# PSUM bank pools opened per phase (first FFN, mixing, second FFN), with the output projection spread over both bank tags

A Trainium2 kernel in Tile, reviewed for correctness before it was run.

## The reference

~~~python
import math
import jax, jax.numpy as jnp
from jax import lax
import numpy as np
D_MODEL = 2048
BATCH = 1
SEQ = 256
DEPTH = 1
DEC_BATCH = 8
DEC_SEQ = 1
PAST_LEN = 2048
PAGE_SIZE = 128
HEAD_DIM = 64
ATT_WIDTH = D_MODEL // 2
N_Q_HEADS = ATT_WIDTH // HEAD_DIM
N_KV_HEADS = 4
GQA_GROUP = N_Q_HEADS // N_KV_HEADS
KV_WIDTH = N_KV_HEADS * HEAD_DIM
RWKV_WIDTH = D_MODEL - ATT_WIDTH
RWKV_HEADS = RWKV_WIDTH // HEAD_DIM
WINDOW = 128
BLOCK = 128
N_BUCKETS = 32
MAX_DISTANCE = 128
DECAY_LORA = 64
AAA_LORA = 64
GATE_LORA = 128
D_FF = 5504
ATT_COLS = ATT_WIDTH + 2 * KV_WIDTH
SHIFT_COLS = 3 * RWKV_WIDTH + DECAY_LORA + AAA_LORA + GATE_LORA
IN_COLS = ATT_COLS + SHIFT_COLS
RMS_EPS = 1e-5
GN_EPS = 64e-5
FFN_RES = 0.5
kernel_name = "hymba_swa_sink_rwkv7_macaron_step"
def rmsnorm(x, g):
    xf = x.astype(jnp.float32)
    y = xf * lax.rsqrt(jnp.mean(xf * xf, axis=-1, keepdims=True) + RMS_EPS)
    return (y * g.astype(jnp.float32)).astype(x.dtype)
def swiglu(x, wg, wu, wd):
    return (jax.nn.silu(x @ wg) * (x @ wu)) @ wd
def t5_bucket(dist):
    n = jnp.maximum(dist, 0)
    max_exact = N_BUCKETS // 2
    nf = jnp.maximum(n, 1).astype(jnp.float32)
    large = max_exact + (jnp.log(nf / max_exact) / math.log(MAX_DISTANCE / max_exact)
                         * (N_BUCKETS - max_exact)).astype(jnp.int32)
    large = jnp.minimum(large, N_BUCKETS - 1)
    return jnp.where(n < max_exact, n, large)
def sink_attention(q, k, v, dist, valid, rel_bias, sinks):
    bias = rel_bias.astype(jnp.float32)[t5_bucket(dist)]
    bias = jnp.transpose(bias, (2, 0, 1)).reshape(N_KV_HEADS, GQA_GROUP, *dist.shape)
    s = jnp.einsum('...qhgd,...khd->...hgqk', q, k).astype(jnp.float32) * (HEAD_DIM ** -0.5) + bias
    s = jnp.where(valid[..., None, None, :, :], s, -jnp.inf)
    sink = sinks.astype(jnp.float32).reshape(N_KV_HEADS, GQA_GROUP)[:, :, None, None]
    m = jnp.maximum(jnp.max(s, axis=-1, keepdims=True), sink)
    p = jnp.exp(s - m)
    denom = jnp.sum(p, axis=-1, keepdims=True) + jnp.exp(sink - m)
    return jnp.einsum('...hgqk,...khd->...qhgd', (p / denom).astype(v.dtype), v)
def swa_prompt(q, k, v, rel_bias, sinks):
    B, S = q.shape[:2]
    nb = S // BLOCK
    qb = q.reshape(B, nb, BLOCK, N_KV_HEADS, GQA_GROUP, HEAD_DIM)
    pad = ((0, 0), (BLOCK, 0), (0, 0), (0, 0))
    kp = jnp.pad(k, pad).reshape(B, nb + 1, BLOCK, N_KV_HEADS, HEAD_DIM)
    vp = jnp.pad(v, pad).reshape(B, nb + 1, BLOCK, N_KV_HEADS, HEAD_DIM)
    kc = jnp.concatenate([kp[:, :-1], kp[:, 1:]], axis=2)
    vc = jnp.concatenate([vp[:, :-1], vp[:, 1:]], axis=2)
    qi = jnp.arange(BLOCK)[:, None]
    kj = jnp.arange(2 * BLOCK)[None, :]
    dist = BLOCK + qi - kj
    blk = jnp.arange(nb)[:, None, None]
    valid = (dist >= 0) & (dist <= WINDOW) & ((blk > 0) | (kj >= BLOCK))
    o = sink_attention(qb, kc, vc, dist, valid, rel_bias, sinks)
    L = min(WINDOW, S)
    return o.reshape(B, S, ATT_WIDTH), k[:, S - L:], v[:, S - L:]
def swa_decode(q, k, v, k_buf, v_buf, rel_bias, sinks):
    B, T = q.shape[:2]
    L = k_buf.shape[1]
    kc = jnp.concatenate([k_buf.astype(k.dtype), k], axis=1)
    vc = jnp.concatenate([v_buf.astype(v.dtype), v], axis=1)
    qi = jnp.arange(T)[:, None]
    kj = jnp.arange(L + T)[None, :]
    dist = L + qi - kj
    valid = (dist >= 0) & (dist <= WINDOW)
    o = sink_attention(q.reshape(B, T, N_KV_HEADS, GQA_GROUP, HEAD_DIM), kc, vc, dist, valid, rel_bias, sinks)
    return o.reshape(B, T, ATT_WIDTH), kc[:, -L:], vc[:, -L:]
def wkv_scan(S0, r, logw, k, v, kk, a):
    xs = tuple(jnp.swapaxes(t, 0, 1) for t in (r, logw, k, v, kk, a))
    def step(S, inp):
        r_t, lw_t, k_t, v_t, kk_t, a_t = inp
        sa = jnp.einsum('bhij,bhj->bhi', S, -kk_t)
        S = (S * jnp.exp(lw_t)[:, :, None, :] + sa[..., None] * (kk_t * a_t)[:, :, None, :]
             + v_t[..., None] * k_t[:, :, None, :])
        return S, jnp.einsum('bhij,bhj->bhi', S, r_t)
    S, ys = lax.scan(step, S0.astype(jnp.float32), xs)
    return S, jnp.swapaxes(ys, 0, 1)
def rwkv_time_mix(proj, shift0, wkv0, mu, w0, w2, a0, a2, g2, k_k, k_a, r_k, ln_w, ln_b):
    f32 = jnp.float32
    B, T = proj.shape[:2]
    prev = jnp.concatenate([shift0[:, None].astype(proj.dtype), proj[:, :-1]], axis=1)
    xm = (proj + mu * (prev - proj)).astype(f32)
    o1, o2, o3 = RWKV_WIDTH, 2 * RWKV_WIDTH, 3 * RWKV_WIDTH
    o4, o5 = o3 + DECAY_LORA, o3 + DECAY_LORA + AAA_LORA
    r, k, v = xm[..., :o1], xm[..., o1:o2], xm[..., o2:o3]
    wl, al, gl = xm[..., o3:o4], xm[..., o4:o5], xm[..., o5:]
    w = -jax.nn.softplus(-(w0.astype(f32) + jnp.tanh(wl) @ w2.astype(f32))) - 0.5
    logw = -jnp.exp(w)
    a = jax.nn.sigmoid(a0.astype(f32) + al @ a2.astype(f32))
    g = jax.nn.sigmoid(gl) @ g2.astype(f32)
    kk = k * k_k.astype(f32)
    k = k * (1.0 + (a - 1.0) * k_a.astype(f32))
    hs = lambda t: t.reshape(B, T, RWKV_HEADS, HEAD_DIM)
    r, logw, k, v, kk, a = hs(r), hs(logw), hs(k), hs(v), hs(kk), hs(a)
    kk = kk / jnp.maximum(jnp.sqrt(jnp.sum(kk * kk, axis=-1, keepdims=True)), 1e-12)
    S, y = wkv_scan(wkv0, r, logw, k, v, kk, a)
    mean = jnp.mean(y, axis=-1, keepdims=True)
    var = jnp.mean((y - mean) ** 2, axis=-1, keepdims=True)
    yn = ((y - mean) * lax.rsqrt(var + GN_EPS)).reshape(B, T, RWKV_WIDTH) * ln_w.astype(f32) + ln_b.astype(f32)
    bonus = jnp.sum(r * k * r_k.astype(f32), axis=-1, keepdims=True) * v
    out = (yn + bonus.reshape(B, T, RWKV_WIDTH)) * g
    return out, proj[:, -1], S
def trunk_layer(x, attend, shift0, wkv0, lp):
    (n1, f1g, f1u, f1d, nm, w_in, sinks, mu, w0, w2, a0, a2, g2,
     k_k, k_a, r_k, ln_w, ln_b, w_out, n2, f2g, f2u, f2d) = lp
    B, T = x.shape[:2]
    x = x + FFN_RES * swiglu(rmsnorm(x, n1), f1g, f1u, f1d)
    h = rmsnorm(x, nm)
    proj = h @ w_in
    q = proj[..., :ATT_WIDTH].reshape(B, T, N_Q_HEADS, HEAD_DIM)
    k = proj[..., ATT_WIDTH:ATT_WIDTH + KV_WIDTH].reshape(B, T, N_KV_HEADS, HEAD_DIM)
    v = proj[..., ATT_WIDTH + KV_WIDTH:ATT_COLS].reshape(B, T, N_KV_HEADS, HEAD_DIM)
    o_att, k_buf, v_buf = attend(q, k, v, sinks)
    o_rwkv, shift, S = rwkv_time_mix(proj[..., ATT_COLS:], shift0, wkv0, mu, w0, w2, a0, a2, g2,
                                     k_k, k_a, r_k, ln_w, ln_b)
    mixed = jnp.concatenate([o_att, o_rwkv.astype(o_att.dtype)], axis=-1)
    x = x + mixed @ w_out
    x = x + FFN_RES * swiglu(rmsnorm(x, n2), f2g, f2u, f2d)
    return x, k_buf, v_buf, S, shift
def setup_inputs(seed: int = 0) -> dict:
    key = jax.random.key(seed)
    ks = jax.random.split(key, 32)
    f32 = jnp.float32
    nrm = lambda k, shape, s: s * jax.random.normal(k, shape, f32)
    L_win = min(WINDOW, PAST_LEN)
    ramp = (jnp.arange(RWKV_WIDTH, dtype=f32) / (RWKV_WIDTH - 1)) ** 0.85
    return {
        "x_prompt": nrm(ks[0], (BATCH, SEQ, D_MODEL), 1.0),
        "x_sample": nrm(ks[1], (DEC_BATCH, DEC_SEQ, D_MODEL), 1.0),
        "cache_k": nrm(ks[2], (DEPTH, DEC_BATCH, L_win, N_KV_HEADS, HEAD_DIM), 1.0),
        "cache_v": nrm(ks[3], (DEPTH, DEC_BATCH, L_win, N_KV_HEADS, HEAD_DIM), 1.0),
        "state_wkv": nrm(ks[4], (DEPTH, DEC_BATCH, RWKV_HEADS, HEAD_DIM, HEAD_DIM), 0.5),
        "state_shift": nrm(ks[5], (DEPTH, DEC_BATCH, SHIFT_COLS), 1.0),
        "rel_bias": nrm(ks[6], (N_BUCKETS, N_Q_HEADS), 0.5),
        "ffn1_norm": 1.0 + nrm(ks[7], (DEPTH, D_MODEL), 0.02),
        "ffn1_w_gate": nrm(ks[8], (DEPTH, D_MODEL, D_FF), D_MODEL ** -0.5),
        "ffn1_w_up": nrm(ks[9], (DEPTH, D_MODEL, D_FF), D_MODEL ** -0.5),
        "ffn1_w_down": nrm(ks[10], (DEPTH, D_FF, D_MODEL), D_FF ** -0.5),
        "mix_norm": 1.0 + nrm(ks[11], (DEPTH, D_MODEL), 0.02),
        "w_in": nrm(ks[12], (DEPTH, D_MODEL, IN_COLS), D_MODEL ** -0.5),
        "attn_sinks": nrm(ks[13], (DEPTH, N_Q_HEADS), 0.5),
        "shift_mu": jax.random.uniform(ks[14], (DEPTH, SHIFT_COLS), f32),
        "decay_w0": -6.0 + 5.0 * ramp[None, :] + nrm(ks[15], (DEPTH, RWKV_WIDTH), 0.05),
        "decay_w2": nrm(ks[16], (DEPTH, DECAY_LORA, RWKV_WIDTH), 0.1 * DECAY_LORA ** -0.5),
        "aaa_a0": nrm(ks[17], (DEPTH, RWKV_WIDTH), 0.1),
        "aaa_a2": nrm(ks[18], (DEPTH, AAA_LORA, RWKV_WIDTH), AAA_LORA ** -0.5),
        "gate_g2": nrm(ks[19], (DEPTH, GATE_LORA, RWKV_WIDTH), GATE_LORA ** -0.5),
        "key_k": 0.85 + nrm(ks[20], (DEPTH, RWKV_WIDTH), 0.02),
        "key_a": 1.0 + nrm(ks[21], (DEPTH, RWKV_WIDTH), 0.02),
        "bonus_r_k": nrm(ks[22], (DEPTH, RWKV_HEADS, HEAD_DIM), 0.1),
        "ln_x_w": 1.0 + nrm(ks[23], (DEPTH, RWKV_WIDTH), 0.02),
        "ln_x_b": nrm(ks[24], (DEPTH, RWKV_WIDTH), 0.02),
        "w_out": nrm(ks[25], (DEPTH, D_MODEL, D_MODEL), D_MODEL ** -0.5),
        "ffn2_norm": 1.0 + nrm(ks[26], (DEPTH, D_MODEL), 0.02),
        "ffn2_w_gate": nrm(ks[27], (DEPTH, D_MODEL, D_FF), D_MODEL ** -0.5),
        "ffn2_w_up": nrm(ks[28], (DEPTH, D_MODEL, D_FF), D_MODEL ** -0.5),
        "ffn2_w_down": nrm(ks[29], (DEPTH, D_FF, D_MODEL), D_FF ** -0.5),
        "final_norm": 1.0 + nrm(ks[30], (D_MODEL,), 0.02),
    }
def reference(x_prompt, x_sample, cache_k, cache_v, state_wkv, state_shift, rel_bias,
              ffn1_norm, ffn1_w_gate, ffn1_w_up, ffn1_w_down, mix_norm, w_in, attn_sinks,
              shift_mu, decay_w0, decay_w2, aaa_a0, aaa_a2, gate_g2, key_k, key_a, bonus_r_k,
              ln_x_w, ln_x_b, w_out, ffn2_norm, ffn2_w_gate, ffn2_w_up, ffn2_w_down, final_norm):
    xp, xs = x_prompt, x_sample
    B = x_prompt.shape[0]
    kp_l, vp_l, sp_l, shp_l = [], [], [], []
    ks_l, vs_l, ss_l, shs_l = [], [], [], []
    for l in range(DEPTH):
        lp = (ffn1_norm[l], ffn1_w_gate[l], ffn1_w_up[l], ffn1_w_down[l], mix_norm[l], w_in[l],
              attn_sinks[l], shift_mu[l], decay_w0[l], decay_w2[l], aaa_a0[l], aaa_a2[l], gate_g2[l],
              key_k[l], key_a[l], bonus_r_k[l], ln_x_w[l], ln_x_b[l], w_out[l],
              ffn2_norm[l], ffn2_w_gate[l], ffn2_w_up[l], ffn2_w_down[l])
        shift0 = jnp.zeros((B, SHIFT_COLS), x_prompt.dtype)
        wkv0 = jnp.zeros((B, RWKV_HEADS, HEAD_DIM, HEAD_DIM), jnp.float32)
        xp, kp, vp, sp, shp = trunk_layer(
            xp, lambda q, k, v, s: swa_prompt(q, k, v, rel_bias, s), shift0, wkv0, lp)
        xs, kd, vd, sd, shd = trunk_layer(
            xs, lambda q, k, v, s, l=l: swa_decode(q, k, v, cache_k[l], cache_v[l], rel_bias, s),
            state_shift[l], state_wkv[l], lp)
        kp_l.append(kp); vp_l.append(vp); sp_l.append(sp); shp_l.append(shp)
        ks_l.append(kd); vs_l.append(vd); ss_l.append(sd); shs_l.append(shd)
    y_prompt = rmsnorm(xp, final_norm)
    y_sample = rmsnorm(xs, final_norm)
    new_k_prompt = jnp.stack(kp_l, 0)
    new_v_prompt = jnp.stack(vp_l, 0)
    new_wkv_prompt = jnp.stack(sp_l, 0)
    new_shift_prompt = jnp.stack(shp_l, 0)
    new_k_sample = jnp.stack(ks_l, 0)
    new_v_sample = jnp.stack(vs_l, 0)
    new_wkv_sample = jnp.stack(ss_l, 0)
    new_shift_sample = jnp.stack(shs_l, 0)
    return (y_prompt, y_sample, new_k_prompt, new_v_prompt, new_wkv_prompt, new_shift_prompt,
            new_k_sample, new_v_sample, new_wkv_sample, new_shift_sample)
_drawn_inputs = setup_inputs
def setup_inputs(seed=0):
    import zlib
    import numpy as np
    out = dict(_drawn_inputs(seed))
    spreads = {}
    factors = {'ffn1_norm': 4.411,
     'attn_sinks': 199.236,
     'decay_w2': 8.0,
     'key_k': 27.502,
     'ln_x_w': 39.762,
     'ln_x_b': 38.82,
     'ffn2_norm': 7.82,
     'final_norm': 20.67,
     'rel_bias': 24.164,
     'bonus_r_k': 3.372}
    for name, (base, spread) in spreads.items():
        noise = np.random.default_rng([zlib.crc32(name.encode()), seed]).standard_normal(out[name].shape)
        drawn = base * np.exp(spread * noise) if base else spread * noise
        out[name] = __import__('jax').numpy.asarray(drawn.astype(out[name].dtype))
    for name, factor in factors.items():
        out[name] = (out[name] * factor).astype(out[name].dtype)
    return out
~~~

## The kernel before

This version passed the check below.

Parts that the change does not touch are left out, as marked.

~~~python
import math
from contextlib import ExitStack, nullcontext
import numpy as np
import concourse.bass as bass
import concourse.tile as tile
from concourse import mybir
F32 = mybir.dt.float32
F32R = mybir.dt.float32r
AF = mybir.ActivationFunctionType
ALU = mybir.AluOpType
AX = mybir.AxisListType
P = 128
NP = 256
NB = 8
T = NP + NB
D = 2048
KD = 16
FF = 5504
NF = 43
NPAIR = 8
NSH = 26
NIN = 38
HALF = (slice(0, 64), slice(64, 128))
PARTS = [8, 7, 7, 7, 7, 7]
BATCH = [2, 2, 2, 2]
CH, NRAW, NHL = 4, 7, 7
NACC, NM = 3, 5
NS, NO, NY, NH, NT, NLD = 38, 8, 8, 40, 18, 6
NWARM = 7
NGM, NKR, NUV, NTT, NBT = 10, 5, 3, 2, 5
NSTEP = 2
DWAIT, RWAIT = (10, 9, 8, 8), (12, 11, 9, 10)
PW = (2, 1, 3, 2, 2)
ALPHA = math.exp(-0.5)
LKV = 26
SEQ = [('b', 0), ('b', 1), ('b', 2), ('b', 3), ('kv', 0), ('kv', 1), ('kv', 2), ('kv', 3), ('q', 0), ('q', 1), ('q', 2), ('q', 3), ('q', 4), ('q', 5), ('q', 6), ('q', 7)]
NSO = (12, 13)
PASS = [[0,1,2,3],[8,9,10,11,4,5],[6,7,12,13,14,15]]
VG1, VGM, VG2, VGF = 0, 16, 32, 48
VMU, VKK, VKA, VA0, VRK, VLW, VLB, VSK, VSD = 64, 90, 98, 106, 114, 122, 130, 138, 154
NVEC = 156
CID, CBO, CCM, CTR, CMK = 0, 128, 256, 384, 512
def body(tc, I, O):
    nc = tc.nc
    V, A, G, TE, SP = nc.vector, nc.scalar, nc.gpsimd, nc.tensor, nc.sync
    cnt = [0]
    def uid(s):
        cnt[0] += 1
        return f"{s}{cnt[0]}"
    def tt(e, out, a, b, op):
        return e.tensor_tensor(out=out, in0=a, in1=b, op=op)
    def stt(out, a, s, b, op0, op1):
        return V.scalar_tensor_tensor(out=out, in0=a, scalar=s, in1=b, op0=op0, op1=op1)
    def ts(e, out, a, s1, op0, s2=None, op1=None):
        k = {} if op1 is None else dict(op1=op1)
        e.tensor_scalar(out=out, in0=a, scalar1=s1, scalar2=s2, op0=op0, **k)
    def act(out, in_, f, **k):
        return A.activation(out=out, in_=in_, func=f, **k)
    def bc(ap, shape):
        return ap.broadcast_to(list(shape))
    def mm(out, lhsT, rhs, start=True, stop=True, **k):
        TE.matmul(out, lhsT, rhs, start=start, stop=stop, **k)
    def pairs(x):
        return x.rearrange("p (b a) -> p a b", a=2)
    def halves(x):
        return x.rearrange("p (a b) -> p a b", a=2)
    def woven(x):
        return x.rearrange("p (a b) -> p b a", a=2)
    tasks = []
    def tick(hold=()):
        for g in list(tasks):
            if g not in hold and next(g, tasks) is tasks:
                tasks.remove(g)
    def drain(only, hold=()):
        while any(g in only for g in tasks):
            tick(hold)
    def spawn(g):
        tasks.append(g)
        return g
    def pause(n):
        for _ in range(n):
            yield
    with ExitStack() as ctx:
        cp = ctx.enter_context(tc.tile_pool(name="cp", bufs=1))
        sp = ctx.enter_context(tc.tile_pool(name="sp", bufs=1))
        wp = ctx.enter_context(tc.tile_pool(name="wp", bufs=1))
        pp = ctx.enter_context(tc.tile_pool(name="pp", bufs=1, space=bass.MemoryType.PSUM))
        dp = ctx.enter_context(tc.tile_pool(name="dp", bufs=1, space=bass.MemoryType.DRAM))
        cur = [None]
        def slot(shape=(P, T), dt=F32, tag="s"):
            return sp.tile(list(shape), dt, tag=tag, bufs={"s": NS, "o": NO, "y": NY}[tag], name=uid(tag))
        def tmp(shape=(P, T), dt=F32):
            pool, n = cur[0]
            return pool.tile(list(shape), dt, tag="t", bufs=n, name=uid("t"))
        def acc():
            return pp.tile([P, 512], F32, tag="acc", bufs=NACC, name=uid("acc"))
        def mp():
            return pp.tile([P, 512], F32, tag="m", bufs=NM, name=uid("m"))
        def chunk(src, n, ahead=True):
            w = n * P
            with tc.high_priority() if ahead else nullcontext():
                raw = pre.pop(0) if pre else None
                ready = raw is not None
                if not ready:
                    raw = wp.tile([P, CH * P], F32, tag="raw", bufs=NRAW, name=uid("raw"))
                hi = wp.tile([P, CH * P], F32R, tag="hi", bufs=NHL, name=uid("hi"))
                lo = wp.tile([P, CH * P], F32R, tag="lo", bufs=NHL, name=uid("lo"))
                if not ready:
                    SP.dma_start(raw[:, :w], src)
                A.copy(hi[:, :w], raw[:, :w])
                cut = tt(V, lo[:, :w], raw[:, :w], hi[:, :w].bitcast(F32), ALU.subtract)
                cuts[:] = [cut.ins]
            return hi, lo
        pre, cuts, taken = [], [], []
        def gemm(ps, src, xs, step=None, rng=None, ahead=True):
            n = len(xs)
            for k0, k1 in [rng] if rng else [(k, min(n, k + CH)) for k in range(0, n, CH)]:
                hi, lo = chunk(src[:, k0 * P:k1 * P], k1 - k0, ahead)
                for k in range(k0, k1):
                    xh, xl = (woven(x) for x in xs[k])
                    o = ps[:, :T].rearrange("p (b a) -> p b a", a=2)
                    c = slice((k - k0) * P, (k - k0 + 1) * P)
                    mm(o, hi[:, c], xh, k == 0, False)
                    mm(o, hi[:, c], xl, False, False)
                    mm(o, lo[:, c], xh, False, k == n - 1)
                if step:
                    step()
        vec = cp.tile([P, NVEC], F32, name="vec")
        C = cp.tile([P, 640], F32, name="C")
        ss = cp.tile([P, NSH, NB], F32, name="ss")
        ones = cp.tile([P, P], F32, name="ones")
        G.memset(ones, 1.0)
        eps = cp.tile([P, 2], F32, name="eps")
        G.memset(eps[:, 0:1], 1e-5)
        G.memset(eps[:, 1:2], 64e-5)
        act(eps[:, 0:1], eps[:, 0:1], AF.Copy)
        warm = mp()
        for _ in range(NWARM):
            mm(warm[:, :P], ones, ones)
        def vc(i):
            return vec[:, i:i + 1]
        class Norm:
            def __init__(self, col, most=2, gain=None):
                self.col, self.most, self.xs, self.sums = col, most, [], [[], []]
                self.gain = gain
            def split(self, x, pin=False, tag="s", e=None):
                k = len(self.xs)
                g = vc(self.col + k) if self.gain is None else self.gain[:, k:k + 1]
                hi, lo = slot(dt=F32R, tag=tag), slot(dt=F32R, tag=tag)
                keep = tc.keep_in_program_order if pin else lambda i: i
                x = pairs(x)
                if e is None:
                    keep(act(halves(hi), x, AF.Copy, scale=g))
                else:
                    ts(e, halves(hi), x, g, ALU.mult)
                keep(stt(halves(lo), x, g, halves(hi).bitcast(F32), ALU.mult, ALU.subtract))
                self.xs.append((hi, lo))
            def square(self, x, e=0, pin=False):
                sq = slot(tag="o")
                keep = tc.keep_in_program_order if pin else lambda i: i
                if e:
                    keep(tt(V, sq, x, x, ALU.mult))
                else:
                    keep(act(sq, x, AF.Square))
                self.sums[e].append(sq)
                if len(self.sums[e]) == self.most:
                    a, b, *c = self.sums[e]
                    keep(tt((G, V)[e], b, b, a, ALU.add))
                    self.sums[e] = [b, *c]
            def rstd(self, r):
                ps = mp()
                p = self.sums[0] + self.sums[1]
                for i, q in enumerate(p):
                    mm(ps[:, :T], ones, q, i == 0, i == len(p) - 1)
                act(r, ps[:, :T], AF.Sqrt, scale=1.0 / D, bias=eps[:, 0:1])
                V.reciprocal(r, r)
                return r
        def early(pi):
            keep = tc.keep_in_program_order
            if pi == 1:
                keep(A.dma_start(vec, I["vec"]))
                keep(A.dma_start(C, I["cst"]))
                keep(A.dma_start(ss, I["shs"]))
        copies = [(n, c, b) for n, c in (("ks", "ck"), ("vs", "cv")) for b in range(NB)]
        def copy_one():
            n, c, b = copies.pop()
            tc.keep_in_program_order(A.dma_start(O[n][b, 0:127, :], I[c][b, 1:128, :]))
        def ffn(nrm, xr, gu, dn, nxt, load, begin=None, side=None):
            rstd = None
            f0 = 0
            for pi, nf in enumerate(PARTS):
                hs = [None] * nf
                late = []
                if begin:
                    early(pi)
                first = pi == 0
                if first:
                    banks = [acc() for _ in range(NACC)] + [mp() for _ in range(NM)]
                    n0 = len(banks) // 2
                    cutk = [0, 2, 4, 8, 12, KD, KD] if begin else [0, 4, 8, 12, KD, KD]
                    for k in range(cutk[1]):
                        load(k)
                    for k0, k1, k2 in zip(cutk, cutk[1:], cutk[2:]):
                        for i, ps in enumerate(banks):
                            xs = nrm.xs + [None] * (KD - len(nrm.xs))
                            gemm(ps, gu[i // 2, i % 2], xs, rng=(k0, k1), ahead=False)
                            k = k2 + i - len(banks)
                            if k >= k1:
                                load(k)
                            if begin:
                                begin(k0, i)
                    for f in range(n0):
                        raw = [tmp(), tmp()]
                        V.tensor_copy(raw[0], banks[2 * f][:, :T])
                        A.copy(raw[1], banks[2 * f + 1][:, :T])
                        late.append((f, *raw))
                for f in range(f0 + n0 if first else f0, f0 + nf):
                    pgu = [acc(), acc()]
                    if first and f == n0:
                        sq = iter(range(KD))
                        def step():
                            for k in [x for _, x in zip(range(2), sq)]:
                                nrm.square(xr[k], k % 2, True)
                    else:
                        step = None
                    if begin and pi and copies:
# ... lines 227 to 235 left out
                    now = [late.pop()]
                    for _ in range(len(late) if last else min(len(late), 2 if first and f == n0 + 1 else 1)):
                        now.append(late.pop(0))
                    for j, pg, pu in now:
                        E = V if last else G
# ... lines 241 to 253 left out
                for o in range(KD):
                    ps = acc()
                    gemm(ps, dn[o, :, f0 * P:(f0 + nf) * P], hs)
                    stt(xr[o], ps[:, :T], 0.5, xr[o], ALU.mult, ALU.add)
                    if pi == len(PARTS) - 1:
                        nxt(o)
                f0 += nf
        def first_ffn(n2):
            xr = []
            def load(k0):
                n1.split(xr[k0], k0 > 1, e=None if k0 else V)
            def nxt(o):
                n2.split(xr[o])
                n2.square(xr[o])
                A.dma_start(xsp[o], xr[o])
            with tc.tile_pool(name="f1", bufs=1) as fp:
                cur[0] = (fp, NH)
                keep = tc.keep_in_program_order
                def weights(i):
                    raw = wp.tile([P, CH * P], F32, tag="raw", bufs=NRAW, name=uid("raw"))
                    keep(SP.dma_start(raw[:, :2 * P], I["gu1"][i // 2, i % 2][:, :2 * P]))
                    pre.append(raw)
                def inputs(n):
                    xg = fp.tile([P, n, T], F32, name=f"xg{len(xr)}")
                    k = KD + len(xr) * T
                    keep(SP.dma_start(xg.rearrange("p k t -> p (k t)"), I["xT"][:, k:k + n * T]))
                    xr.extend(xg[:, j] for j in range(n))
                def begin(k0, i):
                    n = {(2, 0): 2, (2, 2): 2, (4, 1): 2, (4, 3): 2, (8, 1): 2, (8, 3): 2}.get((k0, i))
                    if n:
                        inputs(n)
                x0 = fp.tile([P, T + KD], F32, name="x0")
                keep(SP.dma_start(x0, I["xT"][:, :T + KD]))
                n1 = Norm(VG1, gain=x0[:, T:])
                xr.append(x0[:, :T])
                for i, n in enumerate((1, 0, 0, 0, 0, 2)):
                    weights(i)
                    if n:
                        inputs(n)
                ffn(n1, xr, I["gu1"], I["dn1"], nxt, load, begin)
        def dec_state(fp, XD):
            XR = fp.tile([P, 5, 64], F32, name="XR")
            ps = mp()
            for i in range(5):
                for h in range(2):
                    r = HALF[h]
                    mm(ps[r, i * 64:i * 64 + 64], XD[r, i, :, :], C[r, CID:CID + P][:, r])
            A.copy(XR, ps[:, :320].rearrange("p (c t) -> p c t", c=5))
            yield
# ... lines 303 to 307 left out
            for k in range(64 // n):
                r = slice(k * n, k * n + n)
                S, t1, t2 = (fp.tile(list(shp), F32, tag="sd", bufs=9, name=uid("sd")) for _ in range(3))
# ... lines 311 to 319 left out
        def mixing(n2, n3, XD):
            with tc.tile_pool(name="mx", bufs=1) as mx:
                cur[0] = (mx, NT)
                return mixing_body(mx, n2, n3, XD)
        def mixing_body(mx, n2, n3, XD):
            def fix(shape, name):
                return mx.tile(list(shape), F32, name=name)
            def ring(shape, tag, bufs):
                return mx.tile(list(shape), F32, tag=tag, bufs=bufs, name=uid(tag))
# ... lines 329 to 339 left out
            PJ = [fix((P, 268), f"pj{i}") for i in range(3)]
# ... lines 341 to 349 left out
            scr = [dp.tile([BATCH[b] * 16, 1024], F32, tag=f"sa{b}", name=f"sa{b}") for b in range(nbat)]
            scr2 = [dp.tile([BATCH[b] * 16, 1024], F32, tag=f"sb{b}", name=f"sb{b}") for b in range(nbat)]
            mixed = [None] * 16
            have = [False]
            def win(t):
                ps = acc()
                gemm(ps, I["win"][t], n2.xs, tick)
                if not have[0]:
                    n2.rstd(rs)
                    have[0] = True
                return ps
            def shifted(t, d):
                ps = win(t)
                pj = PJ[t % 3]
                with tc.high_priority():
                    e = tt(V, pj[:, 1:1 + T], ps[:, :T], rs, ALU.mult)
                taken[:] = [e.ins]
# ... lines 367 to 376 left out
            def prep(p, bt, k, xrr, xk, xv):
# ... lines 378 to 389 left out
                act(b, kk, AF.Square)
                yield from pause(PW[0])
                nps = mp()
                mm(nps[:, :T], bo, b)
# ... lines 394 to 401 left out
                act(Wi, cv, AF.Exp, scale=ALPHA)
                tc.keep_in_program_order(act(XD[:, 1, p, :], sg[:, NP:T], AF.Exp, scale=-ALPHA))
                G.tensor_copy(wc[:, p, :], W[:, :, 64])
                yield from pause(PW[1])
                rk = tmp((P, T + 2 * NB))
                stt(b, b, 1e24, kk, ALU.min, ALU.mult)
# ... lines 408 to 413 left out
                BK, KR = ring((P, 4, 3, 64), "bk", 2), ring((P, 3, 4, 64), "kr", NKR)
# ... lines 415 to 420 left out
                for i, src in ((6, kk), (2, b), (3, xv), (4, kx), (5, xrr)):
                    G.tensor_copy(XD[:, i, p, :], src[:, NP:T])
                dq = rk[:, T:].rearrange("p (s b) -> p s b", s=2)
                tt(G, XD[:, 7, p, :], XD[:, 1, p, :], XD[:, 5, p, :], ALU.mult)
                tt(G, dq, XD[:, 2:5:2, p, :], bc(XD[:, 5:6, p, :], (P, 2, NB)), ALU.mult)
                st = [load(I["sT"][p, :, 4 * i:4 * i + 4], (P, 4, 64)) for i in range(2)]
                vp = mp()
                for tb in range(2):
                    TE.transpose(vp[:, tb * P:(tb + 1) * P], xv[:, tb * P:(tb + 1) * P], ident)
                for e in (1, 0):
                    for h in range(2):
                        A.copy(bt.UV[HALF[1 - h], e:4:2, k, HALF[h]],
                               vp[HALF[e], :256].rearrange("p (c t) -> p c t", c=2)[:, :, HALF[h]])
                yield from pause(PW[2])
                bps = mp()
                mm(bps[:, :T + 2 * NB], bo, rk)
# ... lines 437 to 440 left out
                for i in range(NB):
                    for h in range(2):
                        r = HALF[h]
                        x = i // 2 * 2
                        mm(dps[i % 2][HALF[h ^ i % 2], x:x + 2], st[i // 4][r, i % 4, :], XD[r, 6:8, p, i])
                dv = [d[:, 0:NB].rearrange("p (b s) -> p s b", s=2) for d in dps]
                A.copy(XD[:, 0:7:6, p, 0:NB:2], dv[0])
                for h in range(2):
                    A.copy(XD[HALF[h], 0:7:6, p, 1:NB:2], dv[1][HALF[1 - h]])
                tt(V, dq, bps[:, T:T + 2 * NB].rearrange("p (s b) -> p s b", s=2), XD[:, 0:4:3, p, :], ALU.mult)
                tt(V, dq[:, 0], XD[:, 6, p, :], dq[:, 0], ALU.subtract)
                tt(V, XD[:, 7, p, :], dq[:, 0], dq[:, 1], ALU.add)
                yield
                gps = [mp(), mp()]
# ... lines 455 to 479 left out
                BT = ring((P, 4, P), "BT", NBT)
# ... lines 481 to 501 left out
            def chain(bt):
# ... lines 503 to 510 left out
                X = ring((ng * nr, 32, 32), "X", 1)
                Y = ring((ng * nr, nj, 32), "Xt", 1)
# ... lines 513 to 516 left out
                TT = ring((P, n * 4, 64), "TT", NTT)
                for h in range(2):
                    G.memset(TT[h * 64 + 32:h * 64 + 64, :, 0:32], 0.0)
                yield from pause(DWAIT[bt.i])
                for s in range(1, 31):
                    m, w = -(-s // ng), 31 - s
                    t = ring((ng * nr, m, w), "st", 2)
                    shp = (ng * nr, m, w)
                    with tc.issue_after((taken if s == 1 else cuts)[0]):
                        tt(V, t, bc(X[:, s:s + 1, s + 1:], shp), bc(Y[:, :m, s:s + 1], shp), ALU.mult)
                    tt(V, Y[:, :m, s + 1:], Y[:, :m, s + 1:], t, ALU.add)
# ... lines 528 to 532 left out
                for g in range(ng):
                    SP.dma_start(scr2[bt.i].rearrange("r (j g t) -> g r j t", g=ng, t=32)[g], Y[g * nr:(g + 1) * nr])
                yield from pause(1)
                for h in range(2):
                    for blk in range(2):
                        x = h * 64 + blk * 32
                        SP.dma_start(TT[x:x + 32, :, blk * 32:blk * 32 + 32],
                                     scr2[bt.i].rearrange("(h b m) (s t) -> h b s m t", h=2, b=2, s=32)[h, blk])
                yield from pause(RWAIT[bt.i])
                TN = ring((P, n * 4, 32), "TN", 1)
                for h in range(2):
                    with tc.issue_after(taken[0]):
                        V.transpose(TN[h * 64:h * 64 + 32], TT[h * 64:h * 64 + 32, :, 0:32])
                yield
# ... lines 547 to 576 left out
                W, PT = ring((P, n, 3, 64), "W", 1), ring((P, n, 3, 64), "PT", 1)
                N = ring((P, n, 4, 64), "N", 1)
# ... lines 579 to 625 left out
                S = N[:, :, 0, :]
                for c in range(1, 4):
# ... lines 628 to 642 left out
                    S = Sn
                    yield
                for k in range(n):
                    for h in range(2):
                        A.copy(Ys[k][HALF[h], :NP], pY[HALF[1 - h], k * NP:(k + 1) * NP])
                    A.copy(Ys[k][:, NP:T], XD[:, 7, bt.p0 + k, :])
                for k in range(n):
                    A.dma_start(O["wkvp"][bt.p0 + k], S[:, k])
# ... lines 651 to 665 left out
            def gnorm(y):
# ... lines 667 to 669 left out
                act(r, yp[:, :T], AF.Square)
                yield from pause(PW[3])
                vp = mp()
                mm(vp[:, :T], bo, r)
# ... lines 674 to 707 left out
            def attend(t, q):
# ... lines 709 to 719 left out
                for h, sps in enumerate(spp):
# ... lines 721 to 728 left out
                    yield
                yield from pause(PW[4])
                pt = []
                for s1, s0 in sc:
# ... lines 733 to 735 left out
                    TE.transpose(tp[:, 2 * P:3 * P], s1[:, P:256], ident)
                    pa, pb = tmp((P, 256)), tmp((P, P))
                    A.copy(pa, tp[:, 0:256])
                    V.tensor_copy(pb, tp[:, 256:384])
                    pt.append((pa, pb))
                    yield
                yield
# ... lines 743 to 749 left out
            vnd = dp.tile([NB, 256], F32, tag="vnd", name="vnd")
# ... lines 751 to 799 left out
                op = mp()
                for b in range(NB):
                    g, j = b % 4 * 32, b // 4
                    mm(op[g:g + 32, j * P:(j + 1) * P], pt[:, j, g:g + 32], dv[p][:, b])
                oa = tmp((P, 2, P))
                for j in range(2):
                    stt(oa[:, j], vr[p][:, j], s[:, j, P:P + 1], op[:, j * P:(j + 1) * P], ALU.mult, ALU.add)
                yield
                tq = mp()
                for j in range(2):
                    TE.transpose(tq[:, j * P:(j + 1) * P], oa[:, j], ident)
                tv = tq[:, :2 * P].rearrange("p (b x) -> p x b", b=NB)
                for h in range(2):
                    A.copy(od[HALF[h]], tv[HALF[h], h * 4:h * 4 + 4, :])
                for i, q in enumerate(qs):
                    G.tensor_copy(q[:, NP:T], od[:, i])
            shifted(0, la)
            act(tw[0:64, :], la[0:64, :], AF.Tanh)
            shifted(1, sgl)
            act(sgl, sgl, AF.Sigmoid)
            bat, att, bts, qs = [], [], [], []
            for kind, i in SEQ:
                if kind == "b":
                    bt = newbatch(i)
                    for k in range(BATCH[i]):
                        p = bt.p0 + k
                        x = [shifted(2 + 3 * p + j, tmp()) for j in range(3)]
                        spawn(prep(p, bt, k, *x))
                    bat.append(spawn(chain(bt)))
                    bts.append(bt)
                    if len(bat) == len(BATCH):
                        A.dma_start(O["sh"], shc)
                elif kind == "kv":
                    w, p = i // 2, i % 2
                    ps = win(LKV + i)
                    x = slot()
                    (kT, vT)[w][p] = x
                    with tc.high_priority():
                        e = tt(V, x, ps[:, :T], rs, ALU.mult)
                    taken[:] = [e.ins]
                    spawn(kvtask(w, p, x))
                else:
                    ps = win(LKV + 4 + i)
                    q = slot(tag="o")
                    with tc.high_priority():
                        e = stt(q, ps[:, :T], 0.125, rs, ALU.mult, ALU.mult)
                    taken[:] = [e.ins]
                    qs.append(q)
                    att.append([spawn(attend(i, q))])
                    if i % 4 == 3:
                        p = i // 4
                        d = spawn(dec_attend(p, qs[4 * p:]))
                        for a in att[4 * p:]:
                            a.append(d)
                        if p == 0:
                            spawn(dec_load(1, [bat[-1], d]))
            n2.xs = None
            xr = [slot() for _ in range(KD)]
            for o in range(KD):
                SP.dma_start(xr[o], xsp[o])
            def split(i):
                hi, lo = slot(dt=F32R), slot(dt=F32R)
                m = pairs(mixed[i])
                A.copy(halves(hi), m)
                tt(V, halves(lo), m, halves(hi).bitcast(F32), ALU.subtract)
                mixed[i] = (hi, lo)
            def need(ks):
                return [bat[k // 2] for k in ks if k < 8] + [g for k in ks if k > 7 for g in att[k - 8]]
            k0 = 0
            for pi, ks in enumerate(PASS):
                now = need(ks)
                drain(now, [g for g in tasks if g not in now])
                with tc.high_priority():
                    for k in ks:
                        split(k)
                for o in range(KD):
                    ps = acc()
                    gemm(ps, I["wout"][o, :, k0 * P:(k0 + len(ks)) * P], [mixed[k] for k in ks], tick)
                    with tc.high_priority():
                        tt(V, xr[o], ps[:, :T], xr[o], ALU.add)
                    if pi == len(PASS) - 1 and o < CH:
                        n3.split(xr[o], tag="y")
                for k in ks:
                    mixed[k] = None
                k0 += len(ks)
            return xr
        def second_ffn(n3, xr, XD):
            fin = Norm(VGF, 3)
            def load(k):
                if k >= CH:
                    n3.split(xr[k], True, "o" if k in NSO else "s")
            with tc.tile_pool(name="f2", bufs=1) as fp:
                cur[0] = (fp, NH)
                ys = [fp.tile([P, 4, T], F32, tag="y", bufs=4, name=uid("y")) for _ in range(4)]
                rt = fp.tile([88, 8], F32, name="rt")
                def nxt(o):
                    fin.square(xr[o])
                    if o == 0:
                        act(rt[:, 7:8], fin.sums[0][0][0:88, 0:1], AF.Sqrt)
                    act(ys[o // 4][:, o % 4], xr[o], AF.Copy, scale=vc(VGF + o))
                side = dec_state(fp, XD)
                ffn(n3, xr, I["gu2"], I["dn2"], nxt, load, False, side)
                assert next(side, side) is side
                p = fin.sums[0]
                sm, rp, rq, hot = (mp() for _ in range(4))
                for i, q in enumerate(p):
                    for j in range(3):
                        mm(sm[0:88, j:j + 1], q[:, j * 88:j * 88 + 88], ones[:, 0:1], i + j == 0, i > 0,
                           skip_group_check=True)
                for _ in range(4):
                    mm(hot[:, :P], ones, p[1][:, :P])
                act(rt[:, 0:3], sm[0:88, 0:3], AF.Sqrt, scale=1.0 / D, bias=eps[0:88, 0:1])
                V.reciprocal(rt[:, 0:3], rt[:, 0:3])
                for r in (rp, rq):
                    for j in range(3):
                        mm(r[:, j * 88:j * 88 + 88], bc(rt[:, j:j + 1], (88, P)), C[0:88, CID:CID + 88])
                rs = fp.tile([P, T], F32, name="rs")
                A.copy(rs, rq[:, :T])
                for i, (o, n) in enumerate(((0, 1), (1, 1), (2, 2), (12, 1), (4, 4), (13, 1), (8, 2), (14, 1), (10, 2), (15, 1))):
                    y = ys[o // 4][:, o % 4:o % 4 + n]
                    e, r = (V, rp[:, :T]) if o < 12 else (G, rs)
                    tt(e, y, y, bc(r.unsqueeze(1), (P, n, T)), ALU.mult)
                    (SP, A)[i % 2].dma_start(O["yT"][:, o:o + n, :], y)
        xsp = [dp.tile([P, T], F32, tag=f"xsp{o}", name=f"xsp{o}") for o in range(KD)]
        n2, n3 = Norm(VGM), Norm(VG2)
        first_ffn(n2)
        with tc.tile_pool(name="dx", bufs=1) as dx:
            XD = dx.tile([P, 8, NPAIR, NB], F32, name="XD")
            second_ffn(n3, mixing(n2, n3, XD), XD)
OUTS = dict(yT=(P, KD, T), kp=(2, P, P), vp=(2, P, P), ks=(NB, P, 256), vs=(NB, P, 256),
            wkvp=(NPAIR, P, 64), wkvs=(P, 64, 64), sh=(P, NSH, NB + 1))
def _sources():
    att, o = 1536, []
    t = lambda s: np.arange(s, s + P)
    o += [t(att + 3072), t(att + 3200)]
    for p in range(8):
        o += [t(att + j * 1024 + p * P) for j in range(3)]
    o += [t(1024), t(1152), t(1280), t(1408)]
    for q in range(8):
        o.append(_qcols(q))
    return np.concatenate(o)
def _qcols(t):
    p, i = t // 4, t % 4
    return np.concatenate([np.arange(h * 64, h * 64 + 64) for h in (8 * p + i, 8 * p + 4 + i)])
def _buckets():
    n = np.arange(0, 129)
    large = 16 + (np.log(np.maximum(n, 1) / 16.0) / math.log(8.0) * 16).astype(np.int64)
    return np.where(n < 16, n, np.minimum(large, 31))
def layout(i):
    c = np.ascontiguousarray
    f4 = np.float32
    x = np.concatenate([i["x_prompt"][0].T, i["x_sample"][:, 0].T], 1).reshape(KD, P, T).transpose(1, 0, 2)
    a = {"xT": c(np.concatenate([x[:, 0], i["ffn1_norm"][0].reshape(KD, P).T, x[:, 1:].reshape(P, -1)], 1))}
    for n in (1, 2):
        f = lambda w: w.reshape(KD, P, NF, P).transpose(2, 1, 0, 3).reshape(NF, P, D)
        a[f"gu{n}"] = c(np.stack([f(i[f"ffn{n}_w_gate"][0]), f(i[f"ffn{n}_w_up"][0])], 1))
        a[f"dn{n}"] = c(i[f"ffn{n}_w_down"][0].reshape(NF, P, KD, P).transpose(2, 1, 0, 3).reshape(KD, P, FF))
    cols = _sources()
    a["win"] = c(i["w_in"][0][:, cols].reshape(KD, P, NIN, P).transpose(2, 1, 0, 3).reshape(NIN, P, D))
    rows = np.concatenate([1024 + k * P + np.arange(P) if k < 8 else _qcols(k - 8) for ks in PASS for k in ks])
    a["wout"] = c(i["w_out"][0][rows].reshape(KD, P, KD, P).transpose(2, 1, 0, 3).reshape(KD, P, D))
    v = lambda x: x.reshape(-1, P).T
    sc = cols[:NSH * P] - 1536
    heads = np.array([[(2 * p + min(x // 4, 1)) * 4 + x % 4 for g in range(4) for x in range(32)] for p in range(2)])
    a["vec"] = c(np.concatenate([
        v(i["ffn1_norm"][0]), v(i["mix_norm"][0]), v(i["ffn2_norm"][0]), v(i["final_norm"]),
        v(i["shift_mu"][0][sc]), v(i["key_k"][0]), v(i["key_a"][0]), v(i["aaa_a0"][0]),
        v(i["bonus_r_k"][0].reshape(-1)), v(i["ln_x_w"][0]), v(i["ln_x_b"][0]),
        np.broadcast_to(i["attn_sinks"][0], (P, 16)), i["attn_sinks"][0][heads].T], 1))
    e64 = np.kron(np.eye(2), np.ones((64, 64)))
    s, t = np.arange(64)[:, None], np.arange(64)[None, :]
    m = np.concatenate([s < t, s <= t], 1)
    a["cst"] = c(np.concatenate([np.eye(P), e64, np.eye(P) - e64 / 64, np.kron(np.eye(2), s <= t),
                                 np.concatenate([m, m], 0)], 1).astype(f4))
    a["shs"] = c(i["state_shift"][0][:, sc].reshape(NB, NSH, P).transpose(2, 1, 0))
    lw = np.zeros((8, P, 256), f4)
    lw[:, :64, :P] = i["decay_w2"][0].reshape(64, 8, P).transpose(1, 0, 2)
    lw[:, 64, :P] = i["decay_w0"][0].reshape(8, P)
    lw[:, 64:, P:] = i["aaa_a2"][0].reshape(64, 8, P).transpose(1, 0, 2)
    a["lw"] = lw
    a["g2"] = c(i["gate_g2"][0].reshape(P, 8, P).transpose(1, 0, 2))
    bk = _buckets()
    dist = P + np.arange(P)[:, None] - np.arange(2 * P)[None, :]
    ok = (dist >= 0) & (dist <= P)
    rb = i["rel_bias"][bk[np.clip(dist, 0, P)]].transpose(2, 0, 1)
    a["bias"] = c(np.where(ok[None], rb, f4(-1e30)))
    a["bd"] = c(i["rel_bias"][bk[P - np.arange(129)]].T[heads])
    ck, cv = i["cache_k"][0], i["cache_v"][0]
    a["ck"], a["cv"] = c(ck.reshape(NB, P, 256)), c(cv.reshape(NB, P, 256))
    a["kc"] = c(ck.reshape(NB, P, 2, P).transpose(2, 3, 0, 1))
    a["cw"] = c(cv.reshape(NB, P, 2, P).transpose(2, 1, 0, 3))
    a["sT"] = c(i["state_wkv"][0].reshape(NB, 8, 2, 64, 64).transpose(1, 2, 4, 0, 3).reshape(8, P, NB, 64))
    a["st"] = c(i["state_wkv"][0].reshape(NB, 8, 2, 64, 64).transpose(2, 1, 0, 3, 4).reshape(P, 64, 64))
    return a
def unlay(o):
    y = o["yT"].transpose(2, 1, 0).reshape(T, D)
    kv = lambda x: np.ascontiguousarray(x.reshape(2, 2, 64, P).transpose(3, 0, 1, 2)).reshape(1, 1, P, 4, 64)
    wp = o["wkvp"].reshape(16, 64, 64).transpose(0, 2, 1)[None, None]
    ws = o["wkvs"].reshape(2, 8, NB, 64, 64).transpose(2, 1, 0, 3, 4).reshape(1, NB, 16, 64, 64)
    sh = np.empty((9, NSH * P), np.float32)
    sh[:, _sources()[:NSH * P] - 1536] = o["sh"].transpose(2, 1, 0).reshape(9, NSH * P)
    c = np.ascontiguousarray
    return (c(y[None, :NP]), c(y[NP:, None]), kv(o["kp"]), kv(o["vp"]), c(wp), c(sh[None, None, 0]),
            c(o["ks"].reshape(1, NB, P, 4, 64)), c(o["vs"].reshape(1, NB, P, 4, 64)), c(ws), c(sh[None, 1:]))
def kernel(**inputs):
    import concourse.bacc as bacc
    from concourse.bass_utils import run_bass_kernel_spmd
    arrays = layout({k: np.asarray(v) for k, v in inputs.items()})
    nc = bacc.Bacc("TRN2", target_bir_lowering=False, num_devices=1, dynamic_dma_scratch_size=1024)
    I = {k: nc.dram_tensor("in_" + k, v.shape, mybir.dt.from_np(v.dtype), kind="ExternalInput").ap()
         for k, v in arrays.items()}
    O = {k: nc.dram_tensor("out_" + k, s, F32, kind="ExternalOutput").ap() for k, s in OUTS.items()}
    with tile.TileContext(nc, schedule_with_timeline_sim=True) as tc:
        body(tc, I, O)
    r = run_bass_kernel_spmd(nc, [{"in_" + k: v for k, v in arrays.items()}], core_ids=[0])
    return unlay({k: np.asarray(r.results[0]["out_" + k]) for k in OUTS})
~~~

## The change

The kernel kept one PSUM pool for its whole run, with three banks for GEMM accumulators and five for everything else. The change opens a pool per phase instead: 3 + 5 for each FFN and 2 + 6 for mixing, where the small tasks running beside the projections want more scratch banks. In the output projection, every other accumulator comes from the scratch tag, so two accumulator banks do not hold up the GEMMs. The warm-up matmuls move into a function called once the first pool is open.

~~~diff
--- before.py
+++ after.py
@@ -1,6 +1,6 @@
 import math
-from contextlib import ExitStack, nullcontext
+from contextlib import ExitStack, contextmanager, nullcontext
 import numpy as np
 import concourse.bass as bass
 import concourse.tile as tile
 from concourse import mybir
@@ -23,9 +23,9 @@
 HALF = (slice(0, 64), slice(64, 128))
 PARTS = [8, 7, 7, 7, 7, 7]
 BATCH = [2, 2, 2, 2]
 CH, NRAW, NHL = 4, 7, 7
-NACC, NM = 3, 5
+NACC, NM, NPB = 3, 5, 2
 NS, NO, NY, NH, NT, NLD = 38, 8, 8, 40, 18, 6
 NWARM = 7
 NGM, NKR, NUV, NTT, NBT = 10, 5, 3, 2, 5
 NSTEP = 2
@@ -83,20 +83,26 @@
     with ExitStack() as ctx:
         cp = ctx.enter_context(tc.tile_pool(name="cp", bufs=1))
         sp = ctx.enter_context(tc.tile_pool(name="sp", bufs=1))
         wp = ctx.enter_context(tc.tile_pool(name="wp", bufs=1))
-        pp = ctx.enter_context(tc.tile_pool(name="pp", bufs=1, space=bass.MemoryType.PSUM))
         dp = ctx.enter_context(tc.tile_pool(name="dp", bufs=1, space=bass.MemoryType.DRAM))
-        cur = [None]
+        cur, bank = [None], [None]
+        @contextmanager
+        def banks_of(name, *n):
+            with tc.tile_pool(name=name, bufs=1, space=bass.MemoryType.PSUM) as pool:
+                bank[0] = (pool, *n)
+                yield
         def slot(shape=(P, T), dt=F32, tag="s"):
             return sp.tile(list(shape), dt, tag=tag, bufs={"s": NS, "o": NO, "y": NY}[tag], name=uid(tag))
         def tmp(shape=(P, T), dt=F32):
             pool, n = cur[0]
             return pool.tile(list(shape), dt, tag="t", bufs=n, name=uid("t"))
         def acc():
-            return pp.tile([P, 512], F32, tag="acc", bufs=NACC, name=uid("acc"))
+            pool, n, _ = bank[0]
+            return pool.tile([P, 512], F32, tag="acc", bufs=n, name=uid("acc"))
         def mp():
-            return pp.tile([P, 512], F32, tag="m", bufs=NM, name=uid("m"))
+            pool, _, n = bank[0]
+            return pool.tile([P, 512], F32, tag="m", bufs=n, name=uid("m"))
         def chunk(src, n, ahead=True):
             w = n * P
             with tc.high_priority() if ahead else nullcontext():
                 raw = pre.pop(0) if pre else None
@@ -133,11 +139,12 @@
         eps = cp.tile([P, 2], F32, name="eps")
         G.memset(eps[:, 0:1], 1e-5)
         G.memset(eps[:, 1:2], 64e-5)
         act(eps[:, 0:1], eps[:, 0:1], AF.Copy)
-        warm = mp()
-        for _ in range(NWARM):
-            mm(warm[:, :P], ones, ones)
+        def warm():
+            w = mp()
+            for _ in range(NWARM):
+                mm(w[:, :P], ones, ones)
         def vc(i):
             return vec[:, i:i + 1]
         class Norm:
             def __init__(self, col, most=2, gain=None):
@@ -872,9 +879,9 @@
                 with tc.high_priority():
                     for k in ks:
                         split(k)
                 for o in range(KD):
-                    ps = acc()
+                    ps = mp() if o % 2 else acc()
                     gemm(ps, I["wout"][o, :, k0 * P:(k0 + len(ks)) * P], [mixed[k] for k in ks], tick)
                     with tc.high_priority():
                         tt(V, xr[o], ps[:, :T], xr[o], ALU.add)
                     if pi == len(PASS) - 1 and o < CH:
@@ -921,12 +928,17 @@
                     tt(e, y, y, bc(r.unsqueeze(1), (P, n, T)), ALU.mult)
                     (SP, A)[i % 2].dma_start(O["yT"][:, o:o + n, :], y)
         xsp = [dp.tile([P, T], F32, tag=f"xsp{o}", name=f"xsp{o}") for o in range(KD)]
         n2, n3 = Norm(VGM), Norm(VG2)
-        first_ffn(n2)
+        with banks_of("pa", NACC, NM):
+            warm()
+            first_ffn(n2)
         with tc.tile_pool(name="dx", bufs=1) as dx:
             XD = dx.tile([P, 8, NPAIR, NB], F32, name="XD")
-            second_ffn(n3, mixing(n2, n3, XD), XD)
+            with banks_of("pb", NPB, NACC + NM - NPB):
+                xr = mixing(n2, n3, XD)
+            with banks_of("pc", NACC, NM):
+                second_ffn(n3, xr, XD)
 OUTS = dict(yT=(P, KD, T), kp=(2, P, P), vp=(2, P, P), ks=(NB, P, 256), vs=(NB, P, 256),
             wkvp=(NPAIR, P, 64), wkvs=(P, 64, 64), sh=(P, NSH, NB + 1))
 def _sources():
     att, o = 1536, []
~~~

## The check

The check is the build for the chip, then a run in the instruction-level simulator with its race detector on. The run must end, and the outputs must be finite and agree with the reference within bounds. The ways it can end:

A. it passes
B. a data race: two accesses to the same memory (SBUF, PSUM or DRAM) that nothing orders, a PSUM bank conflict among them
C. a semaphore race: a wait that different increments can meet, or an increment or clear that is not ordered with a wait and can change what the wait sees
D. deadlock or hang: instructions wait on each other for ever, whether the build finds the cycle, the simulator stops, or the run times out
E. NaN or inf turns up in an output or on the way
F. wrong values: finite, but they differ from the reference by more than the check allows
G. a read of memory that was never written or still holds another tile's data, or an access out of bounds
H. the build refuses the kernel: no space, an operand or instruction that the hardware rules do not allow, or a check of the builder such as low-precision accumulation
I. the chip stops the program with an error

## The review, before the run

**Capacity.** Each tile is `[P, 512]` F32, which is 2 KiB per partition, or one bank. The pools need 3+5, 2+6 (`NACC + NM - NPB`) and 3+5, eight banks each. No two are open together: `pa` closes before `dx` opens, and `pb` closes before `pc`. Nesting is last-in first-out (`pa{f1}`, `dx{pb{mx}, pc{f2}}`). Space is sufficient.

**Which pool each tile comes from.** `acc()` and `mp()` read `bank[0]` when called, and `banks_of` sets it on entry. The generators run late, so the point to check is when they call `mp()`.
- The mixing tasks advance only through `tick` and `drain`. Both run inside `mixing_body`, hence inside `pb`.
- The three `PASS` groups cover mixed indices 0 to 15. `need` therefore drains every `bat` and `att` entry before `pb` closes, and the chains need their `prep` tasks.
- `dec_state` is created and run in `second_ffn`, so it draws from `pc`.
- `warm()` is called after `pa` opens, and nothing visible calls `mp()` earlier.

**First FFN trip.** `banks = [acc() for _ in range(NACC)] + [mp() for _ in range(NM)]` holds eight banks at once. This would never finish in a 2 + 6 pool, but `ffn` runs only under `pa` and `pc`, both opened with `NACC, NM`. The warm-up tile has no readers after its matmuls, so its slot comes back. The tail takes four `mp()` tiles out of five.

**Slots in mixing, the doubtful place.** The visible `acc` users are `win` and the even output projections, each with one live tile, so two slots still allow overlap. In the output projection, an odd `o` holds one `m` tile across `gemm(..., tick)`, while `tick` lets tasks allocate `m` tiles. The Python call order and tick order are unchanged, and the tasks previously ran beside the projections with five `m` slots. Now there are six, of which the projection holds at most one, leaving the same five.

The projection's `ps` gets its first matmul before the tick, so its place in the tag order is definite. Its remaining matmuls need only weights and `mixed` entries already drained and split, so no running task can block its release. `issue_after` and `keep_in_program_order` only point backwards in code order. No cycle appears. The remaining doubt is an omitted task holding two `acc` tiles across a yield, because `acc` fell from three to two. Nothing shown does that.

**Reuse across phases.** A `pb` bank may have been an `acc` bank in `pa`, last read by a VectorE `stt` and next written by TensorE. Tile must order the release of the old pool before the first write of the new one. The kernel already relies on this in SBUF, where `f1` gives way to `dx` and `mx`, and `mx` to `f2`. Bank conflicts between two engines inside a pool are covered by Tile's tracking.

**Written bits.** `gemm` starts each group with `k == 0`, and the projection's group owns a whole bank under either tag. The `sm` sums start only at `i + j == 0`. By the Trainium skill's PSUM page, that start clears the bits of the whole bank over the written quadrants, so columns 1 and 2 overwrite first. This does not depend on which bank is chosen.

**Reads and numerics.** Shapes and read ranges are the same: `ps[:, :T]` is fully written through the view `o`. Matmul order within each group and the order of additions into `xr[o]` are unchanged, so the results should match the earlier version.

**Names.** `contextmanager` is imported. `warm` becomes a function with no visible leftover use as a tile. `pp` is gone, and no shown line still uses it. `xr` passes from `mixing` to `second_ffn`; it lives in `sp`, which stays open.

**Least trust:** the `m` and `acc` slot counts during the output projection.

Chances: A 87%, B 3%, C 0.5%, D 5%, E 0.5%, F 1%, G 1%, H 1.5%, I 0.5%.

Forecast: A

## The result

The version passed the check. It also gave the right result on a Trainium2 chip.

## Why

**Capacity.** Each `[P, 512]` F32 tile is one PSUM bank. The pools take 3 + 5, then 2 + 6 (`banks_of("pb", NPB, NACC + NM - NPB)`), then 3 + 5, which is eight banks each time. The `with` blocks follow one another, so no two pools are open together.

**The FFN's first part.** `banks = [acc() for _ in range(NACC)] + [mp() for _ in range(NM)]` takes three `acc` and five `m` tiles, and none is read until every K range has passed. `pa` and `pc` give exactly three and five.

A slip here would be to run an FFN under `pb`. In code order, `banks[0]` and `banks[1]` would hold the two `acc` slots. `banks[2]` would be first written in the same round, before the later rounds that finish `banks[0]`. Its first matmul would wait for a release that cannot come until those later rounds are done. Whether the scheduler could run those rounds first was not tried.

**The output projection.** `ps = mp() if o % 2 else acc()` keeps an `m` tile over the `tick` calls in `gemm`. With `CH` at 4, the first entry of `PASS` has four blocks, so all its matmuls come before the single tick. The two entries of six blocks come in chunks of four and two, with a tick after each chunk.

In every case the first matmul, which fixes the tile's place in the ring, precedes the first tick. The add `tt(V, xr[o], ps[:, :T], xr[o], ALU.add)` for one odd `o` is written before the next odd tile's first matmul. In code order, then, the projection holds at most one `m` tile. The tasks keep five of six, the number they had in the version that passed.

Sharing the tag while leaving the split at 3 + 5 would have left them four. Whether that is enough turns on lines left out. Not run.

**Fewer `acc` banks in mixing.** `win` and the even projections each take one `acc` tile and read it soon after the GEMM. Two slots let one be read while the next fills.

**Which pool a late call uses.** `acc()` and `mp()` look up `bank[0]` when they are called, so a generator draws from whichever pool is current when it is resumed. Mixing tasks are resumed by `tick` and `drain` inside `mixing_body`, under `pb`. `dec_state` is created and resumed in `second_ffn`, under `pc`. The warm-up became a function called after `pa` opens. Left at its old place, `mp()` would have tried to unpack `None`.

**Banks that change pool.** A bank last read by VectorE or ScalarE in one phase is next written by TensorE in another, perhaps under another tag. No line shown orders the two explicitly. Tile has to carry the old pool's releases into the new pool's first writes. The run with the race detector on passed, and so did the chip run.

**Sums.** The matmul order within each accumulation group and the order of additions into `xr[o]` do not change. Every `gemm` group starts with `k == 0` in a bank of its own, so the change of bank does not alter the result.

**Not settled.** The largest number of banks the omitted task code holds at once is not visible. That the tasks fit rests on the earlier pass with five `m` banks and on this pass. No run here tells whether the change made the kernel faster.

## On a chip

For this version the chip run closes most of the gap, since it gave the right result on a Trainium2 chip. A simulator pass alone would leave open real engine timing at the banks that pass from one pool to the next: the Trainium skill's PSUM page says the chip does not arbitrate two engines on one bank and quadrant, but raises an error and may return wrong data. That rests on the skill page; nothing shown says how often the chip run was repeated.

## The review in hindsight

The forecast was right. The step that decided it was the slot count in the output projection: "Now there are six, of which the projection holds at most one, leaving the same five." It compares the new split with a version known to pass, so for the `m` tag it does not need a count of the banks in the omitted task code. The second deciding step was that the eight-bank list in `ffn` is reached only under the 3 + 5 pools.

The review's "This would never finish in a 2 + 6 pool" was not tried, and it leaves out that other ready work may be reordered. There is also a small gap. The review wrote "Its remaining matmuls need only weights and `mixed` entries already drained and split, so no running task can block its release." The release is not the last matmul but the VectorE add into `xr[o]`, and the review did not follow that add. It reads `ps` and an `xr[o]` whose load from `xsp[o]` and earlier adds are written before it, and `tc.high_priority()` stands around it. Following it would have led to the same answer.

The 5% on a deadlock was a fair price for the tasks that could not be seen.

## What to carry to other kernels

When one PSUM pool becomes several with different splits, find for each phase the largest set of tiles of a tag that is live at once in code order, and compare it with that phase's slots. When a long-lived tile moves to a tag shared with background tasks, check that the tag grew by at least what the newcomer holds. Where helpers look up the current pool when called, check at which point each generator is resumed, not where it is created.
